# A change to a kernel

A Trainium2 kernel in Tile for eight cores. Each change is traced through the code before it is run; then its result is given, and at the end why.

## The inputs

From the reference program:

~~~python
D_MODEL = 1024
BATCH = 1
SEQ = 512
DEPTH = 2
DA_HEADS = 4
DA_QK_DIM = 64
DA_V_DIM = 2 * DA_QK_DIM
DA_WIDTH = DA_HEADS * DA_V_DIM
Q_BLOCK = 128
HG_HEADS = 4
HG_K = 128
HG_V = 128
HG_KW = HG_HEADS * HG_K
HG_WIDTH = HG_HEADS * HG_V
HG_CHUNK = 64
SG_GROUPS = 8
SG_CHUNK = 128
SG_WIDTH = D_MODEL
SG_GROUP_DIM = SG_WIDTH // SG_GROUPS
REL_BUCKETS = 32
REL_MAX_DIST = 128
D_FF = -(-8 * D_MODEL // (3 * 256)) * 256
N_EVEN = (DEPTH + 1) // 2
N_ODD = DEPTH // 2
EVEN_SPLITS = (DA_WIDTH, DA_WIDTH, DA_WIDTH, HG_KW, HG_KW, HG_KW, HG_WIDTH, HG_WIDTH)
EVEN_IN = sum(EVEN_SPLITS)
ODD_IN = 2 * SG_WIDTH
EPS = 1e-6
kernel_name = 'hybrid_diffattn_hgrn2_sgu_encoder'
_drawn_inputs = setup_float32
def setup_float32(seed: int = 0) -> dict:
    key = jax.random.key(0)
    ks = jax.random.split(key, 22)
    def nrm(k, shape, scale):
        return jax.random.normal(k, shape, jnp.float32) * scale
    return {
        'x': nrm(ks[0], (BATCH, SEQ, D_MODEL), 1.0),
        'rel_bias': nrm(ks[1], (REL_BUCKETS, DA_HEADS), 0.5),
        'norm_mix': 1.0 + nrm(ks[2], (DEPTH, D_MODEL), 0.02),
        'norm_ffn': 1.0 + nrm(ks[3], (DEPTH, D_MODEL), 0.02),
        'norm_final': 1.0 + nrm(ks[4], (D_MODEL,), 0.02),
        'w_in_even': nrm(ks[5], (N_EVEN, D_MODEL, EVEN_IN), D_MODEL ** -0.5),
        'w_out_even': nrm(ks[6], (N_EVEN, DA_WIDTH + HG_WIDTH, D_MODEL), (DA_WIDTH + HG_WIDTH) ** -0.5),
        'lambda_q1': nrm(ks[7], (N_EVEN, DA_QK_DIM), 0.1),
        'lambda_k1': nrm(ks[8], (N_EVEN, DA_QK_DIM), 0.1),
        'lambda_q2': nrm(ks[9], (N_EVEN, DA_QK_DIM), 0.1),
        'lambda_k2': nrm(ks[10], (N_EVEN, DA_QK_DIM), 0.1),
        'da_subln': 1.0 + nrm(ks[11], (N_EVEN, DA_V_DIM), 0.02),
        'hg_lb_fwd': nrm(ks[12], (N_EVEN, HG_KW), 0.1),
        'hg_lb_bwd': nrm(ks[13], (N_EVEN, HG_KW), 0.1),
        'hg_norm': 1.0 + nrm(ks[14], (N_EVEN, HG_V), 0.02),
        'w_in_odd': nrm(ks[15], (N_ODD, D_MODEL, ODD_IN), D_MODEL ** -0.5),
        'sg_norm': 1.0 + nrm(ks[16], (N_ODD, SG_WIDTH), 0.02),
        'sg_w': nrm(ks[17], (N_ODD, SG_GROUPS, SG_CHUNK, SG_CHUNK), SG_CHUNK ** -0.5),
        'sg_b': 1.0 + nrm(ks[18], (N_ODD, SG_GROUPS, SG_CHUNK), 0.1),
        'w_out_odd': nrm(ks[19], (N_ODD, SG_WIDTH, D_MODEL), SG_WIDTH ** -0.5),
        'w_ffn_in': nrm(ks[20], (DEPTH, D_MODEL, 2 * D_FF), D_MODEL ** -0.5),
        'w_ffn_out': nrm(ks[21], (DEPTH, D_FF, D_MODEL), D_FF ** -0.5),
    }
def setup_float32(seed=0):
    import zlib
    import numpy as np
    out = dict(_drawn_inputs(seed))
    spreads = {}
    factors = {'norm_ffn': 3.325,
     'norm_final': 23.544,
     'lambda_q2': 6.661,
     'lambda_k2': 8.0,
     'da_subln': 4.415,
     'hg_norm': 6.483,
     'sg_norm': 106.75,
     'lambda_q1': 64.0,
     'lambda_k1': 64.0,
     'sg_b': 21.487}
    for name, (base, spread) in spreads.items():
        noise = np.random.default_rng([zlib.crc32(name.encode()), seed]).standard_normal(out[name].shape)
        drawn = base * np.exp(spread * noise) if base else spread * noise
        out[name] = __import__('jax').numpy.asarray(drawn.astype(out[name].dtype))
    for name, factor in factors.items():
        out[name] = (out[name] * factor).astype(out[name].dtype)
    return out
def setup_inputs():
    return {k: jnp.asarray(v).astype(jnp.bfloat16) for k, v in setup_float32(0).items()}
~~~

## The kernel

This version passes the check below. Parts that the changes do not touch are left out, as marked.

~~~python
import contextlib
import numpy as np
import ml_dtypes
import concourse.bass as bass
from concourse import mybir
ALL = ("core_a", "core_b", "hbm")
BF = mybir.dt.bfloat16
F32 = mybir.dt.float32
ACT = mybir.ActivationFunctionType
OP = mybir.AluOpType
AX = mybir.AxisListType
G = [list(range(8))]
EPS = 1e-6
LEVELS = [64, 32, 16, 8, 4, 2, 1]
NL = 9 * 128
def input_shard_spec():
    return {
        "rel_bias": (None, ("core_a", "core_b")),
        "sg_w": (None, ALL, None, None),
        "sg_b": (None, ALL, None),
        "sg_norm": (None, ALL),
    }
def _bucket(rel):
    n = abs(rel)
    base = 16 if rel > 0 else 0
    if n < 8:
        return base + n
    for i, t in enumerate((12, 16, 23, 32, 46, 64, 91)):
        if n < t:
            return base + 8 + i
    return base + 15
def _scan_matrices():
    M = np.zeros((128, NL), np.float32)
    for li, B in enumerate(LEVELS):
        for t in range(128):
            mid = (t // (2 * B)) * 2 * B + B
            if t >= mid:
                M[mid:t + 1, li * 128 + t] = 1
            else:
                M[t + 1:mid, li * 128 + t] = 1
    for t in range(128):
        M[:t + 1, 7 * 128 + t] = 1
        M[t + 1:, 8 * 128 + t] = 1
    return M
def _block_masks():
    m = np.zeros((128, 5, 32), np.float32)
    for li, B in enumerate((8, 4, 2, 1)):
        for j in range(128):
            for i in range(32):
                jj = j % 32
                if jj // (2 * B) == i // (2 * B) and (jj // B) % 2 == 0 and (i // B) % 2 == 1:
                    m[j, li, i] = 1
    for j in range(128):
        m[j, 4, j % 32] = 1
    return m
CW = NL + 160
PRE = 7
SW = 128 + 128 + 64
def _constants():
    M = _scan_matrices()
    Mr = M.copy()
    for b in range(9):
        Mr[:, b * 128:(b + 1) * 128] = M[::-1, b * 128:(b + 1) * 128][:, ::-1]
    K = _block_masks()
    Kr = K[::-1, :, ::-1]
    cb = np.zeros((8, 128, CW), np.float32)
    for c in range(8):
        cb[c, :, 0:NL] = M if c % 2 == 0 else Mr
        cb[c, :, NL:NL + 160] = (K if c % 2 == 0 else Kr).reshape(128, 160)
    cs = np.zeros((128, SW), np.float32)
    cs[:, 0:128] = np.eye(128)
    cs[:, 128:256] = np.eye(128)[::-1]
    for b in range(4):
        for p in range(16):
            cs[16 * b + p, 256 + 16 * (3 - b) + p] = 1
            cs[64 + 16 * b + p, 256 + 16 * (3 - b) + p] = 1
    cf = np.zeros((8, 128, 132), np.float32)
    for c in range(8):
        for i in range(128):
            cf[c, i, i % 64] = 1
        cf[c, :, 64:128] = cf[c, :, 0:64]
        cf[c, :, 128] = 1 - c % 2
        cf[c, :, 129] = c % 2
        cf[c, :, 130] = 1 - 2 * (c % 2)
        cf[c, :, 131] = 2 * (c % 2) - 1
    oh = np.zeros((32, 2 * 1280), np.float32)
    for c in range(2):
        for d in range(5):
            for m in range(255):
                blk = 128 * (d - 1) * (1 if c % 2 == 0 else -1)
                oh[_bucket(blk + m - 127), c * 1280 + d * 256 + m] = 1
    bf = ml_dtypes.bfloat16
    return cb.astype(bf), cs.astype(bf), cf, oh.astype(bf)
def kernel(tc, ins, outs):
    nc = tc.nc
    PE, DVE, AC, POOL, SP = nc.tensor, nc.vector, nc.scalar, nc.gpsimd, nc.sync
# ... lines 97 to 102 left out
    with contextlib.ExitStack() as st:
        sb = st.enter_context(tc.sbuf_pool(name="sb", bufs=1))
        wk = st.enter_context(tc.sbuf_pool(name="wk", bufs=2))
# ... lines 106 to 109 left out
        def bank(name, dt=F32):
            return ps.tile([128, 512 if dt == F32 else 1024], dt, name=name, tag="ps")
        def bank2(name, dt=F32):
            return psd.tile([128, 512 if dt == F32 else 1024], dt, name=name, tag="pd")
        tc.keep_in_program_order(AC.preload_act_table_set("natural_log_exp_and_others"))
        cs = sb.tile([128, SW], BF, name="cs")
        AC.dma_start(out=cs[:], in_=cs_d[:, :])
        nrow0 = sb.tile([8, 128], BF, name="nrow0")
        POOL.dma_start(out=nrow0[:], in_=ins["norm_mix"][0].rearrange("(k p) -> k p", p=128))
        nrow = sb.tile([35, 128], BF, name="nrow")
        POOL.dma_start(out=nrow[0:16, :], in_=ins["norm_mix"][:, :].rearrange("l (k p) -> (l k) p", p=128))
        oh = sb.tile([32, 1280], BF, name="oh")
        rb = sb.tile([32, 1], BF, name="rb")
        POOL.dma_start(out=rb[:], in_=ins["rel_bias"][:, :])
        POOL.dma_start(out=nrow[16:32, :], in_=ins["norm_ffn"][:, :].rearrange("l (k p) -> (l k) p", p=128))
        POOL.dma_start(out=nrow[32:33, :], in_=ins["hg_norm"][:, :])
        POOL.dma_start(out=nrow[33:34, :], in_=ins["da_subln"][:, :])
        POOL.dma_start(out=nrow[34:35, :], in_=ins["sg_norm"][:, :])
        lamt = sb.tile([128, 4, 64], BF, name="lamt")
        for i, n in enumerate(("lambda_q1", "lambda_k1", "lambda_q2", "lambda_k2")):
            POOL.dma_start(out=lamt[:, i, :], in_=ins[n][0].partition_broadcast(128))
        xt = []
        xr = x.rearrange("(b p) d -> b p d", p=128)
        for a in range(4):
            t = [par * 3, par + 1, 2 - par, 3 - par * 3][a]
            xa = bg.tile([128, 1024], BF, name=f"x{a}", tag="ev")
            SP.dma_start(out=xa[:], in_=xr[bass.ds(t, 1)].squeeze(0))
            xt.append(xa[:])
        W = ins["w_in_even"][0].rearrange("(k p) n -> p k n", p=128)
        win = sb.tile([128, 8, 896], BF, name="win", tag="win")
        wtok, wch = win[:, :, 0:384], win[:, :, 384:896]
        def load_w(dst, off):
            SP.dma_start(out=dst, in_=W[:, :, bass.ds(off, 128)])
        cb = sb.tile([128, CW], BF, name="cb")
        cf = sb.tile([128, 132], F32, name="cf")
        load_w(wtok[:, :, 0:128], 2048 + par * 512 + head * 128)
        load_w(wch[:, :, 0:128], 1536 + head * 128)
        SP.dma_start(out=cb[:], in_=cb_d[bass.ds(pid, 1)].squeeze(0))
        load_w(wtok[:, :, 128:256], 3072 + head * 128)
        SP.dma_start(out=oh[:], in_=oh_d[:, bass.ds(par * 1280, 1280)])
        SP.dma_start(out=cf[:], in_=cf_d[bass.ds(pid, 1)].squeeze(0))
# ... lines 151 to 155 left out
        wts, queue, after_entry = {}, [], []
        def weight(name, shape, tag):
            if name not in wts:
                wts[name] = sb.tile(shape, BF, name=name, tag=tag)
            return wts[name]
        def enqueue(cost, name, shape, tag, part, src):
            queue.append((cost, lambda: part(weight(name, shape, tag)), src, name))
        def wfi_pieces(l):
            Wf = ins["w_ffn_in"][l].rearrange("(k p) n -> p k n", p=128)
            for h in range(2):
                for q in range(2):
                    enqueue(1.1, f"wfi{l}", [128, 8, 704], ("wfi", "win")[l], lambda w, h=h, q=q: w[:, 4 * q:4 * q + 4, 352 * h:352 * h + 352],
                            Wf[:, 4 * q:4 * q + 4, bass.ds(pid * 352 + 2816 * h, 352)])
        def wfo_pieces(l, c):
            m = 96 if c == 2 else 128
            Wo = ins["w_ffn_out"][l].rearrange("(r f) n -> f r n", r=8)
            for q in range(8):
                enqueue(0.6 if c == 2 else 0.8, f"wfo{l}{c}", [128, 8, 1024], f"wfo{c}", lambda w, q=q: w[0:m, q:q + 1], Wo[c * 128:c * 128 + m, q:q + 1])
        def slot(budget, gate=None):
            first = gate is not None
            while queue and queue[0][0] <= budget + 0.01:
                cost, part, src, _ = queue.pop(0)
                budget -= cost
                dst = part()
                if first:
                    tc.keep_in_program_order(POOL.tensor_copy(dst[0:1, 0, 0:1], gate))
                    first = False
                tc.keep_in_program_order(SP.dma_start(out=dst, in_=src))
        def ensure(name, gate):
            left = [i for i, e in enumerate(queue) if e[3] == name]
            if left:
                slot(sum(e[0] for e in queue[:left[-1] + 1]), gate)
        @contextlib.contextmanager
        def collective(**kw):
            with tc.collective(replica_groups=G, **kw) as cc:
                for f in after_entry:
                    slot(*f)
                after_entry.clear()
                yield cc
        MT = cb[:, 0:NL]
        masks = cb[:, NL:NL + 160].rearrange("p (l i) -> p l i", i=32)
        I, J = cs[:, 0:128], cs[:, 128:256]
# ... lines 198 to 200 left out
        nlow = sb.tile([2, 1], F32, name="nlow")
        DVE.tensor_scalar(nlow[:], I[0:2, 1:2], -1.0, None, OP.mult)
        halves = sb.tile([128, 3, 3, 128], BF, name="halves")
# ... lines 204 to 209 left out
        onesf = sb.tile([64, 128], F32, name="onesf")
        POOL.memset(onesf[:], 1.0)
        nhalf = sb.tile([128, 64], F32, name="nhalf")
        DVE.memset(nhalf[:], -0.5)
        neg1 = sb.tile([128, 1], F32, name="neg1")
        DVE.memset(neg1[:], -1.0)
        ones128 = sb.tile([128, 128], BF, name="ones128")
        DVE.memset(ones128[:], 1.0)
        onesb = ones128[:, 0:1]
        one1 = sb.tile([1, 128], BF, name="one1")
        DVE.memset(one1[:], 1.0)
        def warm(n, r=1):
            w = bank("warm")
            rhs = ones128[:].unsqueeze(1).broadcast_to([128, r, 128])
            for i in range(n):
                tc.keep_in_program_order(PE.matmul(w[:, 0:128 * r].rearrange("p (r t) -> p r t", r=r), lhsT=ones128[:], rhs=rhs, start=True, stop=True))
        def rstd_of(ms, name, eps=True):
            w = ms.shape[-1]
            r = sb.tile([ms.shape[0], w], F32, name=name)
            if eps:
                POOL.tensor_scalar(r[:], ms, EPS, None, OP.add)
                ms = r[:]
            POOL.tensor_tensor(r[:], ms, nhalf[0:ms.shape[0], 0:w], OP.pow)
            return r
        epst = sb.tile([128, 1], F32, name="epst")
        DVE.memset(epst[:], EPS)
        def rstd_act(ms, out_, tmp):
            AC.activation(tmp, ms, ACT.Ln, bias=epst[0:ms.shape[0]])
            AC.activation(out_, tmp, ACT.Exp, scale=-0.5)
        def sig(dst, src, n, name, tag=None):
            e = wk.tile([128, n], BF, name=name + "e", tag="sge")
            AC.activation(e[:], src, ACT.Exp, scale=-1.0)
            DVE.tensor_scalar(e[:], e[:], 2.0 ** 63, None, OP.min)
            l = wk.tile([128, n], F32, name=name + "l", tag="sgl")
            AC.activation(l[:], e[:], ACT.Ln, bias=1.0)
            AC.activation(dst, l[:], ACT.Exp, scale=-1.0)
        warm(50)
        gT0 = sb.tile([128, 8], F32, name="gT0")
# ... lines 248 to 250 left out
        hnT = sb.tile([128, 8, 512], BF, name="hnT", tag="hn")
        ssx = sb.tile([128, 4], F32, name="ssx")
        for a in range(4):
            junk = wk.tile([128, 1024], BF, name="junk", tag="junk")
# ... lines 255 to 258 left out
            r = sb.tile([128, 2], F32, name=f"rx{a}")
            rstd_act(ssx[:, a:a + 1], r[:, 0:1], r[:, 1:2])
            dr = wk.tile([128, 128], BF, name="dr", tag="vn")
            AC.activation(dr[:], I, ACT.Copy, scale=r[:, 0:1])
            T = slice(a * 128, (a + 1) * 128)
# ... lines 264 to 273 left out
        kk = sb.tile([128, 4, 128], BF, name="kk")
        itok = sb.tile([128, 4, 128], BF, name="itok", tag="s6")
        vtok = sb.tile([128, 4, 128], BF, name="vtok", tag="s7")
        payA = sb.tile([128, 8, 4, 16], BF, name="payA")
        payB = sb.tile([128, 8, 4, 16], BF, name="payB")
# ... lines 279 to 283 left out
        def chan(lo, n, name):
            p = bank(name)
            for k in range(8):
                PE.matmul(p[:, 0:n], lhsT=wch[:, k, lo:lo + 128], rhs=hnT[:, k, 0:n], start=k == 0, stop=k == 7)
            return p
        def tok(lo, tiles, name):
            p = bank(name)
            for a in range(tiles):
                for k in range(8):
                    PE.matmul(p[:, a * 128:(a + 1) * 128], lhsT=hnT[:, k, a * 128:(a + 1) * 128], rhs=wtok[:, k, lo:lo + 128], start=k == 0, stop=k == 7)
            return p
        pq = chan(0, 512, "pq")
        ez = sb.tile([128, 512], BF, name="ez")
        lT = sb.tile([128, 4, 128], BF, name="lT", tag="s5")
        for u in range(2):
            U = slice(256 * u, 256 * u + 256)
# ... lines 300 to 302 left out
        gT = sb.tile([128, 35], F32, name="gT")
        pt = bank("pg", BF)
        PE.transpose(pt[:, 0:35], nrow[:], I[0:35, 0:35])
        DVE.tensor_copy(gT[:], pt[:, 0:35])
        gmix1, gffn = gT[:, 8:16], [gT[:, 16:24], gT[:, 24:32]]
        hgc = gT[:, 32:33]
        subc = sb.tile([128, 1], F32, name="subc")
        DVE.tensor_scalar(subc[:], gT[:, 33:34], 0.8, None, OP.mult)
        bd = nc.dram_tensor("bd_scr", [1408], BF)
        brow = sb.tile([1, 1408], BF, name="brow", tag="wfo2")
        POOL.memset(brow[:, 1280:1408], 0.0)
        for lo, hi in ((0, 512), (512, 1024), (1024, 1280)):
            pb = bank("pb")
            PE.matmul(pb[0:1, 0:hi - lo], lhsT=rb[:], rhs=oh[:, lo:hi], start=True, stop=True)
            DVE.tensor_copy(brow[:, lo:hi], pb[0:1, 0:hi - lo])
        SP.dma_start(out=bd[:], in_=brow[0])
        hank = sb.tile([128, 5, 128], BF, name="hank")
        bap = bd[:]
        hank_src = bass.AP(bap.tensor, bap.offset, [[1, 128], [256, 5], [1, 128]])
        SP.dma_start(out=hank[:], in_=hank_src)
        xown = sb.tile([128, 512], BF, name="xown")
        xo = x.rearrange("(b r p) (h f) -> r h b p f", b=4, p=16, h=2)
        for h in range(2):
            SP.dma_start(out=xown[64 * h:64 * h + 64, :], in_=xo[bass.ds(pid, 1)].squeeze(0)[h])
        woe = sb.tile([128, 8, 1024], BF, name="woe", tag="wo")
        for q in range(2):
            SP.dma_start(out=woe[:, 4 * q:4 * q + 4], in_=ins["w_out_even"][0].rearrange("(k p) n -> p k n", p=128)[:, 4 * q:4 * q + 4])
        Wd = ins["w_in_odd"][0].rearrange("(k p) n -> p k n", p=128)
        wfi_pieces(0)
        for c in range(3):
            wfo_pieces(0, c)
        for o in (128, 0):
            for q in range(2):
                enqueue(0.73, "wuv", [128, 8, 256], "wuv", lambda w, o=o, q=q: w[:, 4 * q:4 * q + 4, o:o + 128], Wd[:, 4 * q:4 * q + 4, bass.ds(pid * 128 + 8 * o, 128)])
        for q in range(8):
            enqueue(0.8, "woo", [128, 8, 1024], "wo", lambda w, q=q: w[:, q:q + 1], ins["w_out_odd"][0].rearrange("(k p) n -> p k n", p=128)[:, q:q + 1])
        wfi_pieces(1)
        for c in range(3):
            wfo_pieces(1, c)
        slot(4.4 + PRE * 0.8)
        r4 = lambda t: t[:].rearrange("p (a i) -> p a i", a=4)
        qT = sb.tile([128, 512], BF, name="qT", tag="s0")
        dk = sb.tile([128, 512], BF, name="dk", tag="s1")
        dq = sb.tile([128, 256], BF, name="dq")
        E = sb.tile([128, 9, 4, 128], BF, name="E", tag="wfo1")
        def decays(c):
            for a in range(4):
                pd = bank2("pd")
                PE.matmul(pd[:, 0:384], lhsT=lT[:, a, :], rhs=MT[:, c * 384:(c + 1) * 384], start=True, stop=True)
                AC.activation(E[:, 3 * c:3 * c + 3, a, :], pd[:, 0:384].rearrange("p (l i) -> p l i", l=3), ACT.Exp, scale=-1.0)
        lz = wk.tile([128, 512], F32, name="lz", tag="sgl")
        AC.activation(lz[:], ez[:], ACT.Ln, bias=1.0)
        fz = wk.tile([128, 512], BF, name="fz", tag="sge")
# ... lines 356 to 358 left out
        kT = sb.tile([128, 512], BF, name="kT", tag="s2")
# ... lines 360 to 364 left out
        sq = wk.tile([128, 512], BF, name="sq", tag="act")
# ... lines 366 to 375 left out
        sg = wk.tile([128, 256], BF, name="sg", tag="xc")
        sig(sg[:], pg_[:, 0:256], 256, "sg")
        pgs = sb.tile([128, 256], BF, name="pgs")
        AC.activation(pgs[:], pg_[:, 0:256], ACT.Copy)
        smaj = lambda ap: ap.rearrange("p (b R t) -> p b R t", b=2, R=8)
        km = sb.tile([128, 3, 512], BF, name="km")
        qm = sb.tile([128, 3, 512], BF, name="qm")
        for m_, t_, h_ in ((km, kT, half_k), (qm, qT, half_q)):
            for l in (2, 0, 1):
                (POOL if l == 2 else DVE).tensor_tensor(m_[:, l].rearrange("p (a i) -> p a i", a=4), r4(t_), h_[:, l, :].unsqueeze(1).broadcast_to([128, 4, 128]), OP.mult)
        Kx = sb.tile([128, 8, 512], BF, name="Kx", tag="wfo2")
        Qx = sb.tile([128, 8, 512], BF, name="Qx")
        Ef = E[:].rearrange("p l a i -> p l (a i)")
        DVE.tensor_tensor(Kx[:, 0:3], Ef[:, 0:3], km[:], OP.mult)
        bc = lambda t, n: t[:].unsqueeze(1).broadcast_to([128, n, 512])
        DVE.tensor_tensor(Kx[:, 3:6], Ef[:, 3:6], bc(kT, 3), OP.mult)
        DVE.tensor_tensor(Qx[:, 0:3], Ef[:, 0:3], qm[:], OP.mult)
        DVE.tensor_tensor(Qx[:, 3:6], Ef[:, 3:6], bc(qT, 3), OP.mult)
        DVE.tensor_tensor(Kx[:, 6], Ef[:, 6], kT[:], OP.mult)
        POOL.tensor_tensor(Kx[:, 7], Ef[:, 8], kT[:], OP.mult)
        DVE.tensor_tensor(Qx[:, 6], Ef[:, 6], qT[:], OP.mult)
        POOL.tensor_tensor(Qx[:, 7], Ef[:, 7], qT[:], OP.mult)
        xk = lambda l, a: Kx[:, l, a * 128:(a + 1) * 128]
        xq = lambda l, a: Qx[:, l, a * 128:(a + 1) * 128]
        T32 = sb.tile([128, 4], F32, name="T32")
        DVE.tensor_scalar(T32[:], E[:, 7, :, 127], m0, None, OP.mult)
        DVE.scalar_tensor_tensor(T32[:], E[:, 7, :, 0], m1, T32[:], OP.mult, OP.add)
        QX = sb.tile([128, 3, 128], BF, name="QX")
        POOL.tensor_scalar(QX[:, 0, :], xq(7, 2), T32[:, 1:2], None, OP.mult)
        POOL.tensor_scalar(QX[:, 2, :], xq(7, 3), T32[:, 2:3], None, OP.mult)
        POOL.tensor_scalar(QX[:, 1, :], QX[:, 2, :], T32[:, 1:2], None, OP.mult)
        le = sb.tile([128, 2, 64], F32, name="le")
        POOL.tensor_tensor(le[:, 0], lamt[:, 0], lamt[:, 1], OP.mult)
        POOL.tensor_tensor(le[:, 1], lamt[:, 2], lamt[:, 3], OP.mult)
        ls = sb.tile([128, 2], F32, name="ls")
        DVE.tensor_reduce(ls[:], le[:], AX.X, OP.add)
        lx = sb.tile([128, 2], F32, name="lx")
        AC.activation(lx[:], ls[:], ACT.Exp)
        nlam = sb.tile([128, 1], F32, name="nlam")
        DVE.scalar_tensor_tensor(nlam[:], lx[:, 1:2], -0.2, lx[:, 0:1], OP.add, OP.subtract)
        attT = sb.tile([128, 4, 128], BF, name="attT")
        ess, dgs = [], []
        for qa in range(2):
            es, rs = [], []
            ess.append((es, rs))
            if qa == 1:
                pv_ = tok(256, 4, "pv_")
                AC.activation(vtok[:], r4(pv_), ACT.Copy)
            for s in range(2):
                pss = bank("pss")
                P = slice(64 * s, 64 * s + 64)
                PE.matmul(pss[:], lhsT=dq[P, qa * 128:(qa + 1) * 128], rhs=dk[P, :], start=True, stop=False)
                PE.matmul(pss[:], lhsT=J, rhs=hank[:, 1 - qa:5 - qa, :], start=False, stop=True)
                nm = sb.tile([128, 1], F32, name=f"nm{qa}{s}")
                DVE.tensor_reduce(nm[:], pss[:], AX.X, OP.max, negate=True)
                e = wk.tile([128, 512], BF, name=f"e{s}", tag=("hi", "lo")[s])
                sm = sb.tile([128, 1], F32, name=f"sm{qa}{s}")
                AC.activation(e[:], pss[:], ACT.Exp, bias=nm[:], accum_out=sm[:])
                r = sb.tile([128, 1], F32, name=f"r{qa}{s}")
# ... lines 435 to 437 left out
            c2 = sb.tile([128, 1], F32, name=f"c2{qa}")
            DVE.tensor_tensor(c2[:], rs[1][:], nlam[:], OP.mult)
            dg = wk.tile([128, 2, 128], BF, name="dg", tag="vn")
# ... lines 441 to 452 left out
        attc = sb.tile([128, 6, 128], BF, name="attc")
        PAIRS = [(0, 1), (0, 2), (0, 3), (1, 2), (1, 3), (2, 3)]
        rhsq = {(0, 1): xq(7, 1), (0, 2): QX[:, 0, :], (0, 3): QX[:, 1, :], (1, 2): xq(7, 2), (1, 3): QX[:, 2, :], (2, 3): xq(7, 3)}
        msk = sb.tile([128, 5, 4, 32], BF, name="msk")
        for l0, l1 in ((4, 5), (0, 4)):
# ... lines 458 to 460 left out
            for lv in range(l0, l1):
                for a in range(4):
                    for q in range(4):
                        s1 = slice(a * 128 + 32 * q, a * 128 + 32 * q + 32)
                        s2 = slice(32 * q, 32 * q + 32)
                        L, R = (kT[:, s1], qT[:, s1]) if lv == 4 else (Kx[:, 3 + lv, s1], Qx[:, 3 + lv, s1])
# ... lines 467 to 475 left out
        for qa in range(2):
# ... lines 477 to 481 left out
            pT = wk.tile([128, 4, 128], BF, name="pT", tag="pT")
            pTs.append(pT)
            for h in range(2):
                H = slice(2 * h, 2 * h + 2)
# ... lines 486 to 499 left out
        for b in range(4):
            o_ = po[:, b * 128:(b + 1) * 128]
            for a in range(b):
                PE.matmul(o_, lhsT=itok[:, a, :], rhs=attc[:, PAIRS.index((a, b)), :], start=a == 0, stop=False)
            PE.matmul(o_, lhsT=itok[:, b, :], rhs=attT[:, b, :], start=b == 0, stop=True)
        DVE.tensor_copy(payB[:, :, 0:2, :].rearrange("p R b t -> p b R t"), smaj(po[:, 0:256]))
        AC.activation(payB[:, :, 2:4, :].rearrange("p R b t -> p b R t"), smaj(po[:, 256:512]), ACT.Copy)
        for qa in range(2):
            pv = bank2("pv")
            for k in range(4):
                PE.matmul(pv[:, 0:128], lhsT=vtok[:, k, :], rhs=pTs[qa][:, k, :], start=k == 0, stop=k == 3)
            DVE.tensor_copy(payA[:, :, qa, :], pv[:, 0:128].rearrange("p (R t) -> p R t", R=8))
        for p, _ in reversed(pools):
            p.__exit__(None, None, None)
        ps = st.enter_context(tc.psum_pool(name="ps2", bufs=8))
        warm(24)
        gA = sb.tile([128, 8, 4, 16], BF, name="gA")
        gB = sb.tile([128, 8, 4, 16], BF, name="gB")
        fl = lambda t: t[:].rearrange("p R b t -> p R (b t)")
        with tc.collective(replica_groups=G, shared_outs=[gA[:], gB[:]], sems=2) as cc:
            ra, rb_ = cc.sems
            i1 = cc.remote_dma_broadcast_einops(fl(gB), fl(payB), remote_sem=rb_, rearrange="R p S f -> S p R f")
            i2 = cc.remote_dma_broadcast_einops(fl(gA), fl(payA), remote_sem=ra, rearrange="R p S f -> S p R f")
            cc.wait_inc(rb_, i1, acquire=[gB[:]])
            cc.wait_inc(ra, i2, acquire=[gA[:]])
        oT = sb.tile([128, 8, 64], BF, name="oT")
        b4 = lambda ap: ap.rearrange("p h (b t) -> p h b t", b=4)
        def rev(ap):
            d = [list(e) for e in ap.ap]
            st_, n = d[2]
            d[2] = [-st_, n]
            return bass.AP(ap.tensor, ap.offset + st_ * (n - 1), d)
        ob = sb.tile([128, 4, 64], BF, name="ob")
        og = sb.tile([128, 4, 64], BF, name="og")
        oa = sb.tile([128, 4, 64], BF, name="oa")
        sqo = wk.tile([128, 512], BF, name="sqo", tag="act")
# ... lines 536 to 548 left out
        rso = wk.tile([128, 512], F32, name="rso", tag="ft")
        rsb = wk.tile([128, 512], BF, name="rsb", tag="xc")
        both = ((1, og, hgc), (0, oa, subc[:]))
        for u, src, gc in both:
            U = slice(256 * u, 256 * u + 256)
            PE.matmul(pso[u][:, 0:256], lhsT=ones128[:], rhs=sqo[:, U], start=True, stop=True)
            tc.keep_in_program_order(AC.activation(rso[:, U], pso[u][:, 0:256], ACT.Ln, scale=1.0 / 128, bias=epst[:]))
        for u, src, gc in both:
            U = slice(256 * u, 256 * u + 256)
            tc.keep_in_program_order(AC.activation(rsb[:, U], rso[:, U], ACT.Exp, scale=-0.5))
            DVE.scalar_tensor_tensor(oT[:, 4 * u:4 * u + 4, :].rearrange("p h t -> p (h t)"), src[:].rearrange("p h t -> p (h t)"), gc, rsb[:, U], OP.mult, OP.mult)
        def proj_begin(res):
            ps_ = [bank("op0"), bank("op1")]
            for u in range(2):
                for i, r in enumerate(res):
                    PE.matmul(ps_[u][:, 0:256], lhsT=I, rhs=r[:, 256 * u:256 * u + 256], start=i == 0, stop=False, skip_group_check=True)
            return ps_
        def proj_steps(p, steps, last, after0=None, between=None):
            n = len(steps)
            def one(i, u):
                l, w = steps[i]
                for h in range(2):
                    PE.matmul(p[u][64 * h:64 * h + 64, 0:256], lhsT=l, rhs=w[:, 512 * h + 256 * u:512 * h + 256 * u + 256], start=False, stop=last and i == n - 1, skip_group_check=True)
# ... lines 572 to 583 left out
        def square_sum(p, name):
            junk = wk.tile([128, 512], BF, name=name + "j", tag="junk")
            s = sb.tile([128, 2], F32, name=name + "s")
            for u in range(2):
                AC.activation(junk[:, 256 * u:256 * u + 256], p[u][:, 0:256], ACT.Square, scale=1.0 / 32, accum_out=s[:, u:u + 1])
            pp = bank("rpp")
            for u in range(2):
                tc.keep_in_program_order(PE.matmul(pp[:, 0:1], lhsT=foldp, rhs=s[:, u:u + 1], start=u == 0, stop=u == 1))
            return pp[:, 0:1]
        class Spread:
            def __init__(self, p, name, g):
                self.p, self.name, self.gv = p, name, g.rearrange("p (h j) -> p j h", h=2)
                self.hi = wk.tile([128, 512], BF, name=name + "hi", tag="hi")
                self.mine = wk.tile([128, 4, 128], BF, name=name + "m", tag="mine")
            def evac(self, u):
                for j in (2 * u, 2 * u + 1):
                    c0 = 128 * (j % 2)
                    tc.keep_in_program_order(DVE.tensor_copy(self.hi[:, 128 * j:128 * j + 128], self.p[u][:, c0:c0 + 128]))
            def turn(self, j):
                ptr = bank(f"gt{j}", BF)
                PE.transpose(ptr[:, 0:128], self.hi[:, 128 * j:128 * j + 128], I)
                tc.keep_in_program_order(DVE.tensor_tensor(self.mine[:, j, :].rearrange("p (h t) -> p h t", h=2), ptr[:, 0:128].rearrange("p (h t) -> p h t", h=2), self.gv[:, j, :].unsqueeze(2).broadcast_to([128, 2, 64]), OP.mult))
            def send(self, now, later):
# ... lines 607 to 610 left out
                ev = [bg.tile([128, 8, 128], BF, name=f"{name}e{q}", tag="ev") for q in range(4)]
# ... lines 612 to 622 left out
            def norm(self):
                name = self.name
                pp = square_sum(self.p, name)
                s2 = sb.tile([128, 1], F32, name=name + "q")
                tc.keep_in_program_order(DVE.tensor_scalar(s2[:], pp, EPS, None, OP.add))
                self.r1 = rstd_of(s2[:], name + "t", eps=False)
            def send_row(self, now, later):
                name = self.name
                sd = sb.tile([64, 64], F32, name=name + "sd")
# ... lines 632 to 634 left out
                h = sb.tile([2, 64], BF, name=name + "rh")
                DVE.tensor_copy(h[:], pp[0:2, 0:64])
                r = sb.tile([2, 64], BF, name=name + "r")
                DVE.scalar_tensor_tensor(r[:], h[:], nlow[:], pp[0:2, 0:64], OP.mult, OP.add)
                self.rows = wk.tile([2, 8, 64], BF, name=name + "rw", tag="sgl")
# ... lines 640 to 644 left out
            def spread_row(self):
                pp = bank("rap")
                tc.keep_in_program_order(PE.matmul(pp[:].rearrange("p (R t) -> p R t", R=8), lhsT=ones128[0:2, :], rhs=self.rows[:], start=True, stop=True))
                ra = sb.tile([128, 8, 64], F32, name=self.name + "ra", tag="ra")
                AC.activation(ra[:].rearrange("p R t -> p (R t)"), pp[:], ACT.Copy)
                return ra
            def send_rstd(self, now, later):
                name = self.name
                sd = sb.tile([64, 64], F32, name=name + "sd")
                DVE.tensor_scalar(sd[:], fold[0:64], self.r1[0:64], None, OP.mult)
                pp = bank("npp")
                tc.keep_in_program_order(PE.matmul(pp[:, 0:64], lhsT=onesf[0:64], rhs=sd[:], start=True, stop=True))
                r = sb.tile([128, 64], F32, name=name + "r")
                DVE.tensor_copy(r[:], pp[:, 0:64])
                ra = sb.tile([128, 8, 64], F32, name=name + "ra", tag="ra")
                with collective(shared_outs=[ra[:]], sems=1) as cc:
                    inc = cc.remote_dma_broadcast_einops(ra[:], r[:], remote_sem=cc.sems[0], repeat="R p f -> S p R f")
                    slot(now, r[0:1, 0:1])
                    cc.wait_inc(cc.sems[0], inc, acquire=[ra[:]])
                after_entry.append((later, r[0:1, 0:1]))
                return ra
        def proj_spread(p, steps, name, g):
            sp = Spread(p, name, g)
            proj_steps(p, steps, True, after0=lambda: sp.evac(0), between=sp.turn)
            return sp
        def piece(ev, j, h):
            return ev[j][:, :, 64 * h:64 * h + 64]
        def ffn(l, sp, nxt):
# ... lines 673 to 675 left out
            def mm(*a, **k):
                tc.keep_in_program_order(PE.matmul(*a, skip_group_check=True, **k))
            tiles = lambda t: t.rearrange("m (R t) -> m R t", t=64)
            W = wts[f"wfi{l}"]
            JH = [(j, h) for j in range(4) for h in range(2)]
# ... lines 681 to 701 left out
            for c in range(3):
                m = 96 if c == 2 else 128
                pg, pu = banks[2 * c], banks[2 * c + 1]
                t = wk.tile([128, 512], F32, name="ft", tag="ft")
                tu = wk.tile([128, 512], BF, name="tu", tag="tu")
                def scaled(dst, src, r_):
                    tc.keep_in_program_order(DVE.tensor_tensor(dst, src, r_, OP.mult))
                if c == 2:
                    for z in range(2):
                        Z = slice(256 * z, 256 * z + 256)
# ... lines 712 to 716 left out
                sl = wk.tile([128, 512], BF, name="sl", tag="sl")
# ... lines 718 to 720 left out
                act = wk.tile([128, 512], BF, name="act", tag="act")
                tc.keep_in_program_order(DVE.tensor_tensor(act[0:m, :], tu[0:m, :], sl[0:m, :], OP.mult))
                ga = sb.tile([128, 8, 64], BF, name=f"ga{c}", tag=f"s{5 + c}")
# ... lines 724 to 735 left out
                elif nxt is not None:
                    return proj_spread(p, steps, *nxt)
                else:
                    proj_steps(p, steps, True)
            return p
        sgw = sb.tile([128, 128], BF, name="sgw")
        POOL.dma_start(out=sgw[:], in_=ins["sg_w"][0, 0])
        sgb = sb.tile([1, 128], BF, name="sgb")
        POOL.dma_start(out=sgb[:], in_=ins["sg_b"][0])
        gfin = sb.tile([128, 512], BF, name="gfin")
        for h in range(2):
            POOL.dma_start(out=gfin[64 * h:64 * h + 64, :], in_=ins["norm_final"][512 * h:512 * h + 512].partition_broadcast(64))
        swT = sb.tile([128, 128], BF, name="swT")
        pt = bank("psw", BF)
        PE.transpose(pt[:, 0:128], sgw[:], I)
        DVE.tensor_copy(swT[:], pt[:, 0:128])
        slot(0.8 * (12 - PRE), payA[0:1, 0, 0, 0:1])
        p = proj_begin([xown])
        sp = proj_spread(p, [(oT[:, k, :], woe[:, k, :]) for k in (4, 5, 6, 7, 0, 1, 2, 3)], "fa_", gffn[0])
        sp = ffn(0, sp, ("od_", gmix1))
        res, ev = sp.send(0, 0)
        ensure("wuv", ones128[0:1, 0:1])
        nat = lambda ap: ap.rearrange("p R (b t) -> p b R t", b=4)
        N4 = lambda ap: ap.rearrange("p (b R t) -> p b R t", b=4, R=8)
        pvv, puu = bank("pvv"), bank("puu")
        sp.norm()
        for v, j in ((1, 0), (0, 0), (1, 1), (1, 2), (1, 3), (0, 1), (0, 2), (0, 3)):
            if v and j == 1:
                ra = sp.send_rstd(0.8, 1.6)
            for h in range(2):
                tc.keep_in_program_order(PE.matmul(N4((puu, pvv)[v][:]), lhsT=wts["wuv"][:, j + 4 * h, 128 * v:128 * v + 128], rhs=nat(piece(ev, j, h)), start=j == 0 and h == 0, stop=j == 3 and h == 1))
        vT = sb.tile([128, 512], BF, name="vT", tag="s0")
        uT = sb.tile([128, 512], BF, name="uT", tag="s1")
        vr_ = wk.tile([128, 512], F32, name="vr_", tag="ft")
        ur_ = wk.tile([128, 512], F32, name="ur_", tag="ft")
        tc.keep_in_program_order(DVE.tensor_tensor(N4(vr_[:]), N4(pvv[:]), nat(ra[:]), OP.mult))
        AC.activation(vT[:], vr_[:], ACT.Gelu)
        tc.keep_in_program_order(AC.preload_act_table_set("natural_log_exp_and_others"))
        vq = wk.tile([128, 512], BF, name="vq", tag="hn")
        tc.keep_in_program_order(DVE.tensor_tensor(vq[:], vT[:], vT[:], OP.mult))
        vts = wk.tile([128, 512], BF, name="vts", tag="xc")
# ... lines 777 to 780 left out
        vss = sb.tile([128, 4], F32, name="vss")
# ... lines 782 to 786 left out
        vg = sb.tile([128, 4, 128], BF, name="vg", tag="s2")
        DVE.tensor_copy(vg[:], pvt[:, 0:512].rearrange("p (b c) -> p b c", b=4))
        tc.keep_in_program_order(DVE.tensor_tensor(N4(ur_[:]), N4(puu[:]), nat(ra[:]), OP.mult))
        vsa = sb.tile([128, 8, 4], F32, name="vsa")
        with collective(shared_outs=[vsa[:]], sems=1) as cc:
            (recv,) = cc.sems
            inc = cc.remote_dma_broadcast_einops(vsa[:], vss[:], remote_sem=recv, repeat="R p f -> S p R f")
            slot(0.8, vss[0:1, 0:1])
            cc.wait_inc(recv, inc, acquire=[vsa[:]])
        after_entry.append((2.2, vss[0:1, 0:1]))
        vs1 = sb.tile([128, 4], F32, name="vs1")
        DVE.tensor_reduce(vs1[:], vsa[:].rearrange("p R b -> p b R"), AX.X, OP.add)
        vr = sb.tile([128, 4], F32, name="vr")
        AC.activation(vs1[:], vs1[:], ACT.Ln, scale=1.0 / 1024, bias=epst[:])
        tc.keep_in_program_order(AC.activation(vr[:], vs1[:], ACT.Exp, scale=-0.5))
        tc.keep_in_program_order(AC.activation(uT[:], ur_[:], ACT.Gelu))
        pgt = bank("pgate")
        PE.matmul(pgt[:].rearrange("c (b p) -> c b p", b=4), lhsT=one1[:, 0:128], rhs=sgb[:].unsqueeze(1).broadcast_to([1, 4, 128]), start=True, stop=False, skip_group_check=True)
        for b in range(4):
            vn = wk.tile([128, 128], BF, name="vn", tag="vn")
            DVE.tensor_scalar(vn[:], vg[:, b, :], vr[:, b:b + 1], None, OP.mult)
            PE.matmul(pgt[:, b * 128:(b + 1) * 128], lhsT=vn[:], rhs=swT[:], start=False, stop=b == 3, skip_group_check=True)
        warm(6, 4)
        gpay = sb.tile([128, 8, 64], BF, name="gpay", tag="s3")
        DVE.tensor_tensor(nat(gpay[:]), N4(pgt[:]), N4(uT[:]), OP.mult)
        ggot = sb.tile([128, 8, 64], BF, name="ggot", tag="s4")
        with collective(shared_outs=[ggot[:]], sems=1) as cc:
            (recv,) = cc.sems
            inc = cc.remote_dma_broadcast_einops(ggot[:], gpay[:], remote_sem=recv, rearrange="R p S f -> S p R f")
            slot(1.1, gpay[0:1, 0, 0:1])
            cc.wait_inc(recv, inc, acquire=[ggot[:]])
        after_entry.append((1.1, gpay[0:1, 0, 0:1]))
        ensure("woo", gpay[0:1, 0, 0:1])
        p = proj_begin(res)
        sp = proj_spread(p, [(ggot[:, k, :], wts["woo"][:, k, :]) for k in range(8)], "fb_", gffn[1])
        p = ffn(1, sp, None)
        tc.keep_in_program_order(AC.preload_act_table_set("natural_log_exp_and_others"))
        pp = square_sum(p, "fin")
        pgf = wk.tile([128, 512], F32, name="pgf", tag="ft")
        for u in range(2):
            U = slice(256 * u, 256 * u + 256)
            DVE.tensor_tensor(pgf[:, U], p[u][:, 0:256], gfin[:, U], OP.mult)
        r = sb.tile([128, 2], F32, name="fr")
        rstd_act(pp, r[:, 0:1], r[:, 1:2])
        hn = wk.tile([128, 512], BF, name="hnf", tag="hi")
        fin = sb.tile([128, 8, 512], BF, name="fin", tag="hn")
        ov = out.rearrange("(b R p) (h f) -> h b p R f", b=4, R=8, h=2)
        with tc.collective(replica_groups=G, shared_outs=[fin[0:64], fin[64:128]], sems=2) as cc:
            incs = []
            for h in range(2):
                H = slice(64 * h, 64 * h + 64)
# ... lines 838 to 849 left out
~~~

## The check

Each version is built for the chip and then run in the instruction-level simulator with its race detector on. The run must end, and the outputs must be finite and agree with the reference within bounds. A version can fail by a data race, a semaphore race, a deadlock, NaN or inf, wrong values, a read of memory that it has not written, or a refusal by the build. The simulator fills memory that was never written with NaN and refuses most reads of bytes that still belong to an earlier tile. Tile gives a tile its slot at its first write; tiles of one tag take their slots in the order in which the code first writes them, while other ready work may be reordered; a deadlock over slots is found when the kernel is built.

## Change 1, to the kernel above

~~~diff
--- before.py
+++ after.py
@@ -54,7 +54,7 @@
         m[j, 4, j % 32] = 1
     return m
 CW = NL + 160
-PRE = 7
+PRE = 9
 SW = 128 + 128 + 64
 def _constants():
     M = _scan_matrices()
@@ -125,9 +125,9 @@
         POOL.dma_start(out=nrow[32:33, :], in_=ins["hg_norm"][:, :])
         POOL.dma_start(out=nrow[33:34, :], in_=ins["da_subln"][:, :])
         POOL.dma_start(out=nrow[34:35, :], in_=ins["sg_norm"][:, :])
-        lamt = sb.tile([128, 4, 64], BF, name="lamt")
+        lamt = sb.tile([1, 4, 64], BF, name="lamt")
         for i, n in enumerate(("lambda_q1", "lambda_k1", "lambda_q2", "lambda_k2")):
-            POOL.dma_start(out=lamt[:, i, :], in_=ins[n][0].partition_broadcast(128))
+            POOL.dma_start(out=lamt[:, i, :], in_=ins[n][:, :])
         xt = []
         xr = x.rearrange("(b p) d -> b p d", p=128)
         for a in range(4):
@@ -308,25 +308,29 @@
         hgc = gT[:, 32:33]
         subc = sb.tile([128, 1], F32, name="subc")
         DVE.tensor_scalar(subc[:], gT[:, 33:34], 0.8, None, OP.mult)
+        gfr = wk.tile([1, 1024], BF, name="gfr", tag="junk")
+        POOL.dma_start(out=gfr[:], in_=ins["norm_final"].rearrange("(o d) -> o d", o=1))
         bd = nc.dram_tensor("bd_scr", [1408], BF)
-        brow = sb.tile([1, 1408], BF, name="brow", tag="wfo2")
+        brow = sb.tile([1, 1408], BF, name="brow", tag="wuv")
         POOL.memset(brow[:, 1280:1408], 0.0)
         for lo, hi in ((0, 512), (512, 1024), (1024, 1280)):
             pb = bank("pb")
             PE.matmul(pb[0:1, 0:hi - lo], lhsT=rb[:], rhs=oh[:, lo:hi], start=True, stop=True)
             DVE.tensor_copy(brow[:, lo:hi], pb[0:1, 0:hi - lo])
-        SP.dma_start(out=bd[:], in_=brow[0])
         hank = sb.tile([128, 5, 128], BF, name="hank")
         bap = bd[:]
         hank_src = bass.AP(bap.tensor, bap.offset, [[1, 128], [256, 5], [1, 128]])
-        SP.dma_start(out=hank[:], in_=hank_src)
         xown = sb.tile([128, 512], BF, name="xown")
         xo = x.rearrange("(b r p) (h f) -> r h b p f", b=4, p=16, h=2)
         for h in range(2):
             SP.dma_start(out=xown[64 * h:64 * h + 64, :], in_=xo[bass.ds(pid, 1)].squeeze(0)[h])
         woe = sb.tile([128, 8, 1024], BF, name="woe", tag="wo")
-        for q in range(2):
-            SP.dma_start(out=woe[:, 4 * q:4 * q + 4], in_=ins["w_out_even"][0].rearrange("(k p) n -> p k n", p=128)[:, 4 * q:4 * q + 4])
+        for q in range(4):
+            if q == 1:
+                SP.dma_start(out=bd[:], in_=brow[0])
+            if q == 2:
+                SP.dma_start(out=hank[:], in_=hank_src)
+            SP.dma_start(out=woe[:, 2 * q:2 * q + 2], in_=ins["w_out_even"][0].rearrange("(k p) n -> p k n", p=128)[:, 2 * q:2 * q + 2])
         Wd = ins["w_in_odd"][0].rearrange("(k p) n -> p k n", p=128)
         wfi_pieces(0)
         for c in range(3):
@@ -344,7 +348,8 @@
         qT = sb.tile([128, 512], BF, name="qT", tag="s0")
         dk = sb.tile([128, 512], BF, name="dk", tag="s1")
         dq = sb.tile([128, 256], BF, name="dq")
-        E = sb.tile([128, 9, 4, 128], BF, name="E", tag="wfo1")
+        EK = sb.tile([128, 16, 4, 128], BF, name="EK", tag="wfo2")
+        E = EK[:, 0:9]
         def decays(c):
             for a in range(4):
                 pd = bank2("pd")
@@ -383,19 +388,19 @@
         for m_, t_, h_ in ((km, kT, half_k), (qm, qT, half_q)):
             for l in (2, 0, 1):
                 (POOL if l == 2 else DVE).tensor_tensor(m_[:, l].rearrange("p (a i) -> p a i", a=4), r4(t_), h_[:, l, :].unsqueeze(1).broadcast_to([128, 4, 128]), OP.mult)
-        Kx = sb.tile([128, 8, 512], BF, name="Kx", tag="wfo2")
+        Kx = EK[:, 9:16].rearrange("p l a i -> p l (a i)")
         Qx = sb.tile([128, 8, 512], BF, name="Qx")
-        Ef = E[:].rearrange("p l a i -> p l (a i)")
+        Ef = E.rearrange("p l a i -> p l (a i)")
         DVE.tensor_tensor(Kx[:, 0:3], Ef[:, 0:3], km[:], OP.mult)
         bc = lambda t, n: t[:].unsqueeze(1).broadcast_to([128, n, 512])
         DVE.tensor_tensor(Kx[:, 3:6], Ef[:, 3:6], bc(kT, 3), OP.mult)
         DVE.tensor_tensor(Qx[:, 0:3], Ef[:, 0:3], qm[:], OP.mult)
         DVE.tensor_tensor(Qx[:, 3:6], Ef[:, 3:6], bc(qT, 3), OP.mult)
         DVE.tensor_tensor(Kx[:, 6], Ef[:, 6], kT[:], OP.mult)
-        POOL.tensor_tensor(Kx[:, 7], Ef[:, 8], kT[:], OP.mult)
+        POOL.tensor_tensor(Ef[:, 8], Ef[:, 8], kT[:], OP.mult)
         DVE.tensor_tensor(Qx[:, 6], Ef[:, 6], qT[:], OP.mult)
         POOL.tensor_tensor(Qx[:, 7], Ef[:, 7], qT[:], OP.mult)
-        xk = lambda l, a: Kx[:, l, a * 128:(a + 1) * 128]
+        xk = lambda l, a: (Ef[:, 8] if l == 7 else Kx[:, l])[:, a * 128:(a + 1) * 128]
         xq = lambda l, a: Qx[:, l, a * 128:(a + 1) * 128]
         T32 = sb.tile([128, 4], F32, name="T32")
         DVE.tensor_scalar(T32[:], E[:, 7, :, 127], m0, None, OP.mult)
@@ -404,15 +409,19 @@
         POOL.tensor_scalar(QX[:, 0, :], xq(7, 2), T32[:, 1:2], None, OP.mult)
         POOL.tensor_scalar(QX[:, 2, :], xq(7, 3), T32[:, 2:3], None, OP.mult)
         POOL.tensor_scalar(QX[:, 1, :], QX[:, 2, :], T32[:, 1:2], None, OP.mult)
-        le = sb.tile([128, 2, 64], F32, name="le")
+        le = sb.tile([1, 2, 64], F32, name="le")
         POOL.tensor_tensor(le[:, 0], lamt[:, 0], lamt[:, 1], OP.mult)
         POOL.tensor_tensor(le[:, 1], lamt[:, 2], lamt[:, 3], OP.mult)
-        ls = sb.tile([128, 2], F32, name="ls")
+        ls = sb.tile([1, 2], F32, name="ls")
         DVE.tensor_reduce(ls[:], le[:], AX.X, OP.add)
-        lx = sb.tile([128, 2], F32, name="lx")
+        lx = sb.tile([1, 2], F32, name="lx")
         AC.activation(lx[:], ls[:], ACT.Exp)
+        nl1 = sb.tile([1, 1], F32, name="nl1")
+        DVE.scalar_tensor_tensor(nl1[:], lx[:, 1:2], -0.2, lx[:, 0:1], OP.add, OP.subtract)
+        pnl = bank2("pnl")
+        PE.matmul(pnl[:, 0:1], lhsT=onesf[0:1, :], rhs=nl1[:], start=True, stop=True)
         nlam = sb.tile([128, 1], F32, name="nlam")
-        DVE.scalar_tensor_tensor(nlam[:], lx[:, 1:2], -0.2, lx[:, 0:1], OP.add, OP.subtract)
+        DVE.tensor_copy(nlam[:], pnl[:, 0:1])
         attT = sb.tile([128, 4, 128], BF, name="attT")
         ess, dgs = [], []
         for qa in range(2):
@@ -512,6 +521,11 @@
         for p, _ in reversed(pools):
             p.__exit__(None, None, None)
         ps = st.enter_context(tc.psum_pool(name="ps2", bufs=8))
+        pgn = bank("pgn")
+        for h in range(2):
+            PE.matmul(pgn[64 * h:64 * h + 64, :], lhsT=one1[:, 0:64], rhs=gfr[:, 512 * h:512 * h + 512], start=True, stop=True, skip_group_check=True)
+        gfin = sb.tile([128, 512], BF, name="gfin")
+        AC.activation(gfin[:], pgn[:], ACT.Copy)
         warm(24)
         gA = sb.tile([128, 8, 4, 16], BF, name="gA")
         gB = sb.tile([128, 8, 4, 16], BF, name="gB")
@@ -742,14 +756,11 @@
         POOL.dma_start(out=sgw[:], in_=ins["sg_w"][0, 0])
         sgb = sb.tile([1, 128], BF, name="sgb")
         POOL.dma_start(out=sgb[:], in_=ins["sg_b"][0])
-        gfin = sb.tile([128, 512], BF, name="gfin")
-        for h in range(2):
-            POOL.dma_start(out=gfin[64 * h:64 * h + 64, :], in_=ins["norm_final"][512 * h:512 * h + 512].partition_broadcast(64))
         swT = sb.tile([128, 128], BF, name="swT")
         pt = bank("psw", BF)
         PE.transpose(pt[:, 0:128], sgw[:], I)
         DVE.tensor_copy(swT[:], pt[:, 0:128])
-        slot(0.8 * (12 - PRE), payA[0:1, 0, 0, 0:1])
+        slot(0.8 * (15 - PRE), payA[0:1, 0, 0, 0:1])
         p = proj_begin([xown])
         sp = proj_spread(p, [(oT[:, k, :], woe[:, k, :]) for k in (4, 5, 6, 7, 0, 1, 2, 3)], "fa_", gffn[0])
         sp = ffn(0, sp, ("od_", gmix1))
@@ -761,7 +772,7 @@
         sp.norm()
         for v, j in ((1, 0), (0, 0), (1, 1), (1, 2), (1, 3), (0, 1), (0, 2), (0, 3)):
             if v and j == 1:
-                ra = sp.send_rstd(0.8, 1.6)
+                ra = sp.send_rstd(0.8, 2.4)
             for h in range(2):
                 tc.keep_in_program_order(PE.matmul(N4((puu, pvv)[v][:]), lhsT=wts["wuv"][:, j + 4 * h, 128 * v:128 * v + 128], rhs=nat(piece(ev, j, h)), start=j == 0 and h == 0, stop=j == 3 and h == 1))
         vT = sb.tile([128, 512], BF, name="vT", tag="s0")
@@ -791,7 +802,7 @@
         with collective(shared_outs=[vsa[:]], sems=1) as cc:
             (recv,) = cc.sems
             inc = cc.remote_dma_broadcast_einops(vsa[:], vss[:], remote_sem=recv, repeat="R p f -> S p R f")
-            slot(0.8, vss[0:1, 0:1])
+            slot(1.1, vss[0:1, 0:1])
             cc.wait_inc(recv, inc, acquire=[vsa[:]])
         after_entry.append((2.2, vss[0:1, 0:1]))
         vs1 = sb.tile([128, 4], F32, name="vs1")
@@ -815,7 +826,7 @@
             inc = cc.remote_dma_broadcast_einops(ggot[:], gpay[:], remote_sem=recv, rearrange="R p S f -> S p R f")
             slot(1.1, gpay[0:1, 0, 0:1])
             cc.wait_inc(recv, inc, acquire=[ggot[:]])
-        after_entry.append((1.1, gpay[0:1, 0, 0:1]))
+        after_entry.append((2.0, gpay[0:1, 0, 0:1]))
         ensure("woo", gpay[0:1, 0, 0:1])
         p = proj_begin(res)
         sp = proj_spread(p, [(ggot[:, k, :], wts["woo"][:, k, :]) for k in range(8)], "fb_", gffn[1])
~~~

### Trace

1. The hunks in order.
 - `PRE` goes from 7 to 9.
 - `lamt` shrinks to one partition and loses its broadcast.
 - `gfr` is new: `wk`, tag `junk`, POOL DMA.
 - `brow` moves from tag `wfo2` to `wuv`.
 - The `bd` store and `hank` load move between four `woe` DMAs.
 - `E` (was tag `wfo1`) and `Kx` (was `wfo2`) become views of one tile `EK` under `wfo2`. `Kx` loses index 7, and `Ef[:, 8]` is multiplied in place instead.
 - The lambda chain runs on one partition, then a matmul into `pnl` spreads it.
 - `gfin` is made from `pgn` in `ps2`, and its two DMAs are removed.
 - Slot budgets change: 15 for 12, 2.4 for 1.6, 1.1 for 0.8, 2.0 for 1.1.

2. Does the first `slot` reach a weight whose tag is still busy? The budget is 4.4 + 9·0.8 = 11.6. It takes four `wfi0` pieces at 1.1, eight `wfo00` pieces and one `wfo01` piece at 0.8, leaving about 0. The old `E` sat in `wfo1`, so this piece would have been first written ahead of `E`. Now `wfo1` holds only `wfo01` and later `wfo11`, so the slot is empty.

3. The second slot has 0.8·6 = 4.8, which takes `wfo01` pieces 1 to 6. One piece stays queued, then the eight `wfo02` pieces. So `wfo02` (tag `wfo2`) is not first written before the ffn. `EK` is first written in `decays` and last read by the score products, all emitted before `payA`/`payB` are sent. The tag order is `EK`, `wfo02`, `wfo12`, and each waits on readers already emitted.

4. Can the further-advanced queue cause starvation or an early claim later? The budgets inside `ffn` and `send` are partly left out. The queue is consumed from the head. A position 3 pieces ahead (19 against 16) stays at least level under the same budgets, so no piece comes later than before. An early claim of `wo` by `woo` (piece 32) needs 13 further pieces, and every slot that could issue them follows the `fa_` projection that reads `woe`. `wfi1` takes `win`, read long before. `wfo10` starts at piece 44. Reaching it during the first ffn would take all of `woo` and `wfi1` as well, which the passing kernel's later `ensure("woo", ...)` makes implausible.

5. The `woo` count, assuming none was issued in the ffn: 0.8 gives 1, `later` 2.4 gives 3, 1.1 gives 1, 2.2 gives 2, 1.1 gives 1. That is 8. `ensure("woo", ...)` then finds an empty `left` and does nothing, while `wts["woo"]` exists. The old count was 7 with one from `ensure`. If some were issued earlier, later budgets run into `wfi1`, which is legal. The 2.0 entry takes one `wfi1` piece at 1.1 (0.9 is left). Every gate copies one element into the piece before its DMA writes the same bytes; both are accesses to one tile, which Tile orders.

6. `brow` is 2816 bytes and `wuv` is 8·256·2 = 4096 bytes, so the size is unchanged. `wuv` is first written after the `bd` store in the code, and the store depends only on `pb` matmuls and a memset. No cycle arises.

7. Store and load order for `bd`: q = 0 loads `woe[0:2]`; q = 1 stores `bd`, then loads 2:4; q = 2 loads `hank`, then 4:6; q = 3 loads 6:8. All eight slices are covered. The Trainium skill page on DMA says that a shared queue does not order a read after a write; only the completion semaphore does. The pair is still a write then a read of one DRAM tensor in program order, and that dependency, not adjacency, supplies the wait. Inserted DMAs do not remove it. The largest index read is 127 + 4·256 + 127 = 1278, inside 1408.

8. `EK` is 16·512·2 = 16384 bytes, and `wfo02` is 8·1024·2 = 16384 bytes, so the tag does not grow. `E` covers 0:9 and `decays` fills 3c to 3c+2 for c up to 2. `Kx` covers 9:16, seven slices, written at 0:3, 3:6 and 6. The printed reader takes `Kx[:, 3 + lv, s1]` with lv 0 to 3, so at most 6; lv 4 uses `kT`. `xk(7, a)` is redirected to `Ef[:, 8]`. Does anything printed read the plain decay 8 after the in-place product? `T32` reads index 7 and `Qx[:, 7]` reads `Ef[:, 7]`. None does. Lines 441 to 452 and most of 467 to 499 are left out. The in-place multiply has the same address for input and output on each core's own partitions, so GpSimd's unsynchronised cores do not matter.

9. Lambda chain: `ins[n][:, :]` is [1, 64], matching `lamt[:, i, :]`. `le`, `ls`, `lx` and `nl1` all live on partition 0 and are written in full. The matmul has `onesf[0:1, :]` [1, 128] F32 and `nl1` [1, 1] F32, giving [128, 1]. `onesf` was memset earlier. One product with 1.0 reproduces the value, and fp32 operands are already used with `onesf` elsewhere. `start=True` overwrites that column, and DVE reads only that column. `pnl` is in tag `pd`, released after the copy; its producers do not depend on later `pd` tiles.

10. `gfr` is [1, 1024] BF, 2048 bytes, equal to `junk`. It is the fifth tile of a two-slot tag; the earlier ones are released by the norm loop. The next printed `junk` tile is in `square_sum`, after `pgn` has read `gfr`. No third claimant is printed between.

11. `pgn`: h = 0 writes partitions 0–63, h = 1 writes 64–127, each with K = 1, M = 64, N = 512, exactly one bank. Does the second `start=True` clear the first half? The Trainium skill's PSUM page limits the clearing to the quadrants written, so 0–1 and 2–3 are separate, and nothing accumulates anyway. The page also allows different column tiles in one bank, and both use row tile 0. `one1` is written. The copy reads all 128 × 512. The layout equals the old `gfin`: `norm_final[512h:512h+512]` on rows 64h on.

12. Does the extra bank hurt `ps2`? It is freed after the ScalarE copy, which depends only on early data. Slots come from a free pool, so later sets of eight live banks are not shifted. The removed `gfin` DMAs had no other reader than `pgf`, which now follows the copy through the tile.

13. Nothing found breaks. The riskiest new access is the in-place `Ef[:, 8]` with `Kx` cut to seven slices; the redirecting `xk` lambda closes it for the printed readers. The left-out readers and the slot budgets hold the remaining doubt. The forecast is a pass.

Verdict before the run: it passes the check (chance of passing: 86 in 100).

### Result

The version passed the check.

## Why change 1 passed

A near version deadlocked:

~~~text
concourse.bass_interp.DeadlockException: Deadlock detected!
Tile pd_433 (needed by I-434, InstMatmult from kernel.py::355) is waiting for a slot of tag 'pd' (without tag= or offset=, a tile's tag is its name) of pool 'pp' (bufs=3); all of that tag's slots are held by pd_424, pd_427, pd_430.
Tile E_419 (needed by I-426, InstActivation from kernel.py::356) is waiting for a slot of tag 'wfo1' of pool 'sb' (bufs=1); all of that tag's slots are held by wfo01_414.
If the tiles on a line above must be live at the same time, raise bufs= for their tag or give some of them another tag.
[cut]
~~~

From that version to this one:

~~~diff
--- before.py
+++ after.py
@@ -312,5 +312,5 @@
         POOL.dma_start(out=gfr[:], in_=ins["norm_final"].rearrange("(o d) -> o d", o=1))
         bd = nc.dram_tensor("bd_scr", [1408], BF)
-        brow = sb.tile([1, 1408], BF, name="brow", tag="wfo2")
+        brow = sb.tile([1, 1408], BF, name="brow", tag="wuv")
         POOL.memset(brow[:, 1280:1408], 0.0)
         for lo, hi in ((0, 512), (512, 1024), (1024, 1280)):
@@ -349,5 +349,6 @@
         dk = sb.tile([128, 512], BF, name="dk", tag="s1")
         dq = sb.tile([128, 256], BF, name="dq")
-        E = sb.tile([128, 9, 4, 128], BF, name="E", tag="wfo1")
+        EK = sb.tile([128, 16, 4, 128], BF, name="EK", tag="wfo2")
+        E = EK[:, 0:9]
         def decays(c):
             for a in range(4):
@@ -388,7 +389,7 @@
             for l in (2, 0, 1):
                 (POOL if l == 2 else DVE).tensor_tensor(m_[:, l].rearrange("p (a i) -> p a i", a=4), r4(t_), h_[:, l, :].unsqueeze(1).broadcast_to([128, 4, 128]), OP.mult)
-        Kx = sb.tile([128, 8, 512], BF, name="Kx", tag="wfo2")
+        Kx = EK[:, 9:16].rearrange("p l a i -> p l (a i)")
         Qx = sb.tile([128, 8, 512], BF, name="Qx")
-        Ef = E[:].rearrange("p l a i -> p l (a i)")
+        Ef = E.rearrange("p l a i -> p l (a i)")
         DVE.tensor_tensor(Kx[:, 0:3], Ef[:, 0:3], km[:], OP.mult)
         bc = lambda t, n: t[:].unsqueeze(1).broadcast_to([128, n, 512])
@@ -397,8 +398,8 @@
         DVE.tensor_tensor(Qx[:, 3:6], Ef[:, 3:6], bc(qT, 3), OP.mult)
         DVE.tensor_tensor(Kx[:, 6], Ef[:, 6], kT[:], OP.mult)
-        POOL.tensor_tensor(Kx[:, 7], Ef[:, 8], kT[:], OP.mult)
+        POOL.tensor_tensor(Ef[:, 8], Ef[:, 8], kT[:], OP.mult)
         DVE.tensor_tensor(Qx[:, 6], Ef[:, 6], qT[:], OP.mult)
         POOL.tensor_tensor(Qx[:, 7], Ef[:, 7], qT[:], OP.mult)
-        xk = lambda l, a: Kx[:, l, a * 128:(a + 1) * 128]
+        xk = lambda l, a: (Ef[:, 8] if l == 7 else Kx[:, l])[:, a * 128:(a + 1) * 128]
         xq = lambda l, a: Qx[:, l, a * 128:(a + 1) * 128]
         T32 = sb.tile([128, 4], F32, name="T32")
~~~

The riskiest place is the first weight prefetch. `slot(4.4 + PRE * 0.8)` with `PRE = 9` spends 11.6: four `wfi0` pieces at 1.1, eight `wfo00` at 0.8, then one `wfo01` piece. That piece takes tag `wfo1` (bufs=1) before `decays` first writes `E`.

In the near version `E` still had `tag="wfo1"`. Its message shows this: `E_419` waits for tag `wfo1`, held by `wfo01_414`. The exponentials that write `E` then cannot run, so `pd_424`, `pd_427` and `pd_430` stay held and `pd_433` waits. `wfo01` is freed only by its readers in the ffn, which need results computed from `E`. The message prints the waits; that last link is inferred, since part of the ffn is left out.

`EK = sb.tile([128, 16, 4, 128], BF, name="EK", tag="wfo2")` with `E = EK[:, 0:9]` removes the conflict. The second `slot` spends 4.8 on six more `wfo01` pieces, 19 in all, while the first `wfo02` piece is the 21st. So `EK` is first written before `wfo02`. At `PRE = 7` the first slot stopped after seven `wfo00` pieces, which protected the old `tag="wfo1"`.

The deciding rule, from the text of the check and the message: one slot goes to the tile written first. `Kx` in slices 9 to 15, with index 7 redirected to `Ef[:, 8]`, makes both fit 16384 bytes.

On a chip. No chip run of this version is shown, and a pass in the simulator leaves that open.

The trace in hindsight. The forecast was right. Steps 2 and 3 decided it: they counted the `wfo01` piece into the first slot and `wfo02` out of the first two.

Step 6 is false in "depends only on `pb` matmuls and a memset": the bytes stored are also written by `DVE.tensor_copy(brow[:, lo:hi], pb[0:1, 0:hi - lo])`, three copies. Step 4's "needs 13 further pieces" is right as a count of what comes first: nine weight pieces up to `wfo02`'s end and four `wuv`; the first `woo` piece is then the 14th.

Step 4's equal-budget argument holds, since the queue order is unchanged and no budget shrank; its "implausible" was a guess over left-out `ffn` and `send`; step 8 rested on left-out readers of `Ef[:, 8]`. The pass settles these doubts for the simulator.

To carry over. When a prefetch budget grows, count the pieces it now issues and check whether the first piece of a new tag comes ahead of a scratch tile sharing that single slot, whose results the weight's readers need.
